# Storage of the low-order weight part in the weight-splitting step of the projection units

A Trainium2 kernel in Tile, reviewed for correctness before it was run.

## The reference

~~~python
import jax, jax.numpy as jnp
from jax import lax
import numpy as np
D_MODEL = 2048
BATCH = 1
SEQ = 256
DEPTH = 2
HEAD_DIM = 64
HALF_DIM = HEAD_DIM // 2
N_MIXERS = 4
N_HEADS_PER_MIXER = 8
MIX_WIDTH = N_MIXERS * N_HEADS_PER_MIXER * HEAD_DIM
IN_COLS = 4 * MIX_WIDTH + N_HEADS_PER_MIXER
N_QK_NORMED = 3
ROPE_THETA = 10000.0
RMS_EPS = 1e-6
Q_BLOCK = 128
DILATED_SEGMENTS = ((128, 1), (512, 4), (2048, 16))
MOBA_BLOCK = 256
MOBA_TOPK = 3
MOBA_Q_CHUNK = 64
NEG = -1e30
SCALE = HEAD_DIM ** -0.5
kernel_name = "hybrid_parallel_heads_dilated_stickbreak_moba_fox"
def rms_norm(x, g):
    xf = x.astype(jnp.float32)
    y = xf * lax.rsqrt(jnp.mean(xf * xf, axis=-1, keepdims=True) + RMS_EPS)
    return y * g.astype(jnp.float32)
def head_rms_norm(t, g):
    return t * lax.rsqrt(jnp.mean(t * t, axis=-1, keepdims=True) + RMS_EPS) * g.astype(jnp.float32)
def rope_tables(seq):
    inv = 1.0 / (ROPE_THETA ** (jnp.arange(0, HEAD_DIM, 2, dtype=jnp.float32) / HEAD_DIM))
    ang = jnp.arange(seq, dtype=jnp.float32)[:, None] * inv[None, :]
    return jnp.cos(ang), jnp.sin(ang)
def apply_rope(t, cos, sin):
    t1, t2 = t[..., :HALF_DIM], t[..., HALF_DIM:]
    return jnp.concatenate([t1 * cos - t2 * sin, t2 * cos + t1 * sin], axis=-1)
def banded_attention(q, k, v, span):
    L = q.shape[-2]
    lead = q.shape[:-2]
    nb = -(-L // Q_BLOCK)
    Lp = nb * Q_BLOCK
    pad = [(0, 0)] * len(lead) + [(0, Lp - L), (0, 0)]
    q, k, v = (jnp.pad(t, pad) for t in (q, k, v))
    qb = q.reshape(*lead, nb, Q_BLOCK, HEAD_DIM)
    kb = k.reshape(*lead, nb, Q_BLOCK, HEAD_DIM)
    vb = v.reshape(*lead, nb, Q_BLOCK, HEAD_DIM)
    zero = jnp.zeros_like(kb[..., :1, :, :])
    kwin = jnp.concatenate([jnp.concatenate([zero, kb[..., :-1, :, :]], axis=-3), kb], axis=-2)
    vwin = jnp.concatenate([jnp.concatenate([zero, vb[..., :-1, :, :]], axis=-3), vb], axis=-2)
    s = jnp.einsum('...nqd,...nkd->...nqk', qb, kwin) * SCALE
    blk = jnp.arange(nb)[:, None]
    qpos = blk * Q_BLOCK + jnp.arange(Q_BLOCK)[None, :]
    kpos = (blk - 1) * Q_BLOCK + jnp.arange(2 * Q_BLOCK)[None, :]
    dist = qpos[:, :, None] - kpos[:, None, :]
    mask = (dist >= 0) & (dist <= span) & (kpos[:, None, :] >= 0)
    s = jnp.where(mask, s, NEG)
    lse = jax.nn.logsumexp(s, axis=-1)
    p = jnp.exp(s - lse[..., None])
    o = jnp.einsum('...nqk,...nkd->...nqd', p, vwin)
    return o.reshape(*lead, Lp, HEAD_DIM)[..., :L, :], lse.reshape(*lead, Lp)[..., :L]
def dilated_attention(q, k, v):
    bsz, nh, seq, hd = q.shape
    outs, lses = [], []
    for window, dil in DILATED_SEGMENTS:
        L = seq // dil
        sub = lambda t: t.reshape(bsz, nh, L, dil, hd).swapaxes(2, 3)
        o, lse = banded_attention(sub(q), sub(k), sub(v), window // dil)
        outs.append(o.swapaxes(2, 3).reshape(bsz, nh, seq, hd))
        lses.append(lse.swapaxes(2, 3).reshape(bsz, nh, seq))
    w = jax.nn.softmax(jnp.stack(lses, axis=0), axis=0)
    return sum(w[i][..., None] * outs[i] for i in range(len(outs)))
def stick_breaking_attention(q, k, v):
    bsz, nh, seq, hd = q.shape
    kpos = jnp.arange(seq)
    def block(i):
        qi = lax.dynamic_slice_in_dim(q, i * Q_BLOCK, Q_BLOCK, axis=2)
        z = jnp.einsum('bhqd,bhkd->bhqk', qi, k) * SCALE
        qpos = i * Q_BLOCK + jnp.arange(Q_BLOCK)
        causal = kpos[None, :] < qpos[:, None]
        log_1mb = jnp.where(causal, jax.nn.log_sigmoid(-z), 0.0)
        after = lax.cumsum(log_1mb, axis=3, reverse=True) - log_1mb
        log_a = jnp.where(causal, jax.nn.log_sigmoid(z) + after, NEG)
        return jnp.einsum('bhqk,bhkd->bhqd', jnp.exp(log_a), v)
    out = lax.map(block, jnp.arange(seq // Q_BLOCK))
    return out.transpose(1, 2, 0, 3, 4).reshape(bsz, nh, seq, hd)
def moba_attention(q, k, v):
    bsz, nh, seq, hd = q.shape
    nblk = -(-seq // MOBA_BLOCK)
    sp = nblk * MOBA_BLOCK
    pad = [(0, 0), (0, 0), (0, sp - seq), (0, 0)]
    kb = jnp.pad(k, pad).reshape(bsz, nh, nblk, MOBA_BLOCK, hd)
    vb = jnp.pad(v, pad).reshape(bsz, nh, nblk, MOBA_BLOCK, hd)
    kmean = jnp.mean(kb, axis=3)
    topk = min(MOBA_TOPK, nblk)
    b_idx = jnp.arange(bsz)[:, None, None, None]
    h_idx = jnp.arange(nh)[None, :, None, None]
    blk_ids = jnp.arange(nblk)
    def chunk(i):
        start = i * MOBA_Q_CHUNK
        qi = lax.dynamic_slice_in_dim(q, start, MOBA_Q_CHUNK, axis=2)
        qpos = start + jnp.arange(MOBA_Q_CHUNK)
        qblk = qpos // MOBA_BLOCK
        gate = jnp.einsum('bhqd,bhnd->bhqn', qi, kmean)
        gate = jnp.where(blk_ids[None, :] < qblk[:, None], gate, NEG)
        _, sel = lax.top_k(gate, topk)
        valid = sel < qblk[None, None, :, None]
        ks = kb[b_idx, h_idx, sel]
        vs = vb[b_idx, h_idx, sel]
        s_sel = jnp.einsum('bhqd,bhqnkd->bhqnk', qi, ks) * SCALE
        s_sel = jnp.where(valid[..., None], s_sel, NEG).reshape(bsz, nh, MOBA_Q_CHUNK, topk * MOBA_BLOCK)
        own = start // MOBA_BLOCK
        k_own = lax.dynamic_index_in_dim(kb, own, axis=2, keepdims=False)
        v_own = lax.dynamic_index_in_dim(vb, own, axis=2, keepdims=False)
        s_own = jnp.einsum('bhqd,bhkd->bhqk', qi, k_own) * SCALE
        own_pos = own * MOBA_BLOCK + jnp.arange(MOBA_BLOCK)
        s_own = jnp.where(own_pos[None, :] <= qpos[:, None], s_own, NEG)
        p = jax.nn.softmax(jnp.concatenate([s_sel, s_own], axis=-1), axis=-1)
        p_sel = p[..., :topk * MOBA_BLOCK].reshape(bsz, nh, MOBA_Q_CHUNK, topk, MOBA_BLOCK)
        p_own = p[..., topk * MOBA_BLOCK:]
        return (jnp.einsum('bhqnk,bhqnkd->bhqd', p_sel, vs)
                + jnp.einsum('bhqk,bhkd->bhqd', p_own, v_own))
    out = lax.map(chunk, jnp.arange(seq // MOBA_Q_CHUNK))
    return out.transpose(1, 2, 0, 3, 4).reshape(bsz, nh, seq, hd)
def forgetting_attention(q, k, v, log_f):
    bsz, nh, seq, hd = q.shape
    cum = lax.cumsum(log_f, axis=2)
    kpos = jnp.arange(seq)
    def block(i):
        qi = lax.dynamic_slice_in_dim(q, i * Q_BLOCK, Q_BLOCK, axis=2)
        fi = lax.dynamic_slice_in_dim(cum, i * Q_BLOCK, Q_BLOCK, axis=2)
        s = jnp.einsum('bhqd,bhkd->bhqk', qi, k) * SCALE + fi[..., :, None] - cum[..., None, :]
        qpos = i * Q_BLOCK + jnp.arange(Q_BLOCK)
        s = jnp.where(kpos[None, :] <= qpos[:, None], s, NEG)
        return jnp.einsum('bhqk,bhkd->bhqd', jax.nn.softmax(s, axis=-1), v)
    out = lax.map(block, jnp.arange(seq // Q_BLOCK))
    return out.transpose(1, 2, 0, 3, 4).reshape(bsz, nh, seq, hd)
def setup_inputs(seed: int = 0) -> dict:
    key = jax.random.key(seed)
    ks = jax.random.split(key, 7)
    x = jax.random.normal(ks[0], (BATCH, SEQ, D_MODEL), jnp.float32)
    norm_gain = 1.0 + 0.02 * jax.random.normal(ks[1], (DEPTH, D_MODEL), jnp.float32)
    w_in = jax.random.normal(ks[2], (DEPTH, D_MODEL, IN_COLS), jnp.float32) * D_MODEL ** -0.5
    q_norm_gain = 1.0 + 0.02 * jax.random.normal(ks[3], (DEPTH, N_QK_NORMED, HEAD_DIM), jnp.float32)
    k_norm_gain = 1.0 + 0.02 * jax.random.normal(ks[4], (DEPTH, N_QK_NORMED, HEAD_DIM), jnp.float32)
    forget_bias = jax.random.uniform(ks[5], (DEPTH, N_HEADS_PER_MIXER), jnp.float32, 1.0, 5.0)
    w_out = jax.random.normal(ks[6], (DEPTH, MIX_WIDTH, D_MODEL), jnp.float32) * MIX_WIDTH ** -0.5
    return {"x": x, "norm_gain": norm_gain, "w_in": w_in, "q_norm_gain": q_norm_gain,
            "k_norm_gain": k_norm_gain, "forget_bias": forget_bias, "w_out": w_out}
def reference(x, norm_gain, w_in, q_norm_gain, k_norm_gain, forget_bias, w_out):
    bsz, seq, _ = x.shape
    cos, sin = rope_tables(seq)
    for layer in range(DEPTH):
        h = rms_norm(x, norm_gain[layer])
        proj = jnp.einsum('bsd,dc->bsc', h, w_in[layer].astype(jnp.float32))
        qkv = proj[..., :3 * MIX_WIDTH].reshape(bsz, seq, 3, N_MIXERS, N_HEADS_PER_MIXER, HEAD_DIM)
        qkv = qkv.transpose(2, 3, 0, 4, 1, 5)
        q, k, v = qkv[0], qkv[1], qkv[2]
        gate = proj[..., 3 * MIX_WIDTH:4 * MIX_WIDTH]
        log_f = jax.nn.log_sigmoid(proj[..., 4 * MIX_WIDTH:]
                                   + forget_bias[layer].astype(jnp.float32)).transpose(0, 2, 1)
        qn, kn = q_norm_gain[layer], k_norm_gain[layer]
        o_a = dilated_attention(apply_rope(head_rms_norm(q[0], qn[0]), cos, sin),
                                apply_rope(head_rms_norm(k[0], kn[0]), cos, sin), v[0])
        o_b = stick_breaking_attention(q[1], k[1], v[1])
        o_c = moba_attention(apply_rope(head_rms_norm(q[2], qn[1]), cos, sin),
                             apply_rope(head_rms_norm(k[2], kn[1]), cos, sin), v[2])
        o_d = forgetting_attention(head_rms_norm(q[3], qn[2]), head_rms_norm(k[3], kn[2]), v[3], log_f)
        y = jnp.stack([o_a, o_b, o_c, o_d], axis=1)
        y = y.transpose(0, 3, 1, 2, 4).reshape(bsz, seq, MIX_WIDTH)
        y = y * jax.nn.silu(gate)
        x = x + jnp.einsum('bsc,cd->bsd', y, w_out[layer].astype(jnp.float32)).astype(x.dtype)
    return x
_drawn_inputs = setup_inputs
def setup_inputs(seed=0):
    import zlib
    import numpy as np
    out = dict(_drawn_inputs(seed))
    spreads = {}
    factors = {'norm_gain': 5.144, 'q_norm_gain': 8.0, 'k_norm_gain': 8.0}
    for name, (base, spread) in spreads.items():
        noise = np.random.default_rng([zlib.crc32(name.encode()), seed]).standard_normal(out[name].shape)
        drawn = base * np.exp(spread * noise) if base else spread * noise
        out[name] = __import__('jax').numpy.asarray(drawn.astype(out[name].dtype))
    for name, factor in factors.items():
        out[name] = (out[name] * factor).astype(out[name].dtype)
    return out
~~~

## The kernel before

This version passed the check below.

Parts that the change does not touch are left out, as marked.

~~~python
import math
from contextlib import ExitStack
import numpy as np
import concourse.bass as bass
import concourse.tile as tile
from concourse import mybir
from concourse._compat import with_exitstack
from concourse.masks import make_identity
F32 = mybir.dt.float32
F32R = mybir.dt.float32r
AF = mybir.ActivationFunctionType
OP = mybir.AluOpType
AX = mybir.AxisListType
P = 128
D_MODEL = 2048
SEQ = 256
DEPTH = 2
HD = 64
NH = 8
MIXW = 2048
KT = D_MODEL // P
CW = 512
NT = SEQ // P
EPS = 1e-6
SCALE = HD ** -0.5
NEG = -1e30
A, B, C, D = range(4)
IN_ORDER = [
# ... lines 29 to 32 left out
FAST = 10
HC = CW // 2
HW = HC + NH // 2
KIND = {"q": 0, "k": 1, "v": 2, "g": 3}
OUT_MIX = [B, A, D, C]
NORM_IDX = {A: 0, C: 1, D: 2}
N_MASK = 384 + 256 + 384
def halved(c):
    return c < len(IN_ORDER) and IN_ORDER[c][2] is not None
def units_of_layer():
    two = [(0, 1), (2, 3)]
    slow = [(c, s, h) for c in range(FAST) for s in range(4) for h in ([(0, 1, 2, 3)] if halved(c) else two)]
    fast = [(c, s, x) for c in range(FAST, len(IN_ORDER)) for s in range(4) for x in range(4)]
    units, slow = slow[:10], slow[10:]
    for c in range(FAST, len(IN_ORDER)):
        units, slow = units + slow[:4], slow[4:]
        for s in range(4):
            units, fast = units + fast[:4] + slow[:1], fast[4:]
            slow = slow[1:]
    units += slow
    o = len(IN_ORDER)
    for c in (0, 1):
        for s in range(3):
            units += [(o + c, s, h) for h in two]
    for c in (0, 1):
        units += [(o + c, 3, h) for h in two]
    for c in (2, 3):
        for s in range(4):
            units += [(o + c, s, h) for h in two]
    return units
LAT = 3.0
class Plan:
    def __init__(self):
        self.clock = {}
        self.ready = {}
        self.last = {}
        self.table = None
    def now(self):
        return self.clock.get("T", 0.0)
    def run(self, eng, cost, outs, ins):
        start = self.clock.get(eng, 0.0)
        for t in ins:
            start = max(start, self.ready.get(t, 0.0))
        for t in outs:
            start = max(start, self.last.get(t, 0.0))
        end = start + cost
        self.clock[eng] = end
        for t in outs:
            self.ready[t] = max(self.ready.get(t, 0.0), end + (LAT if eng == "Q" else 0.13))
        for t in (*outs, *ins):
            self.last[t] = max(self.last.get(t, 0.0), end)
def _tile_of(a):
    t = getattr(a, "tensor", None)
    return None if t is None else t.name
class Engine:
    def __init__(self, plan, eng, name):
        self.plan, self.eng, self.name = plan, eng, name
    def __getattr__(self, op):
        f = getattr(self.eng, op)
        def call(*args, **kw):
            r = f(*args, **kw)
            aps = [a for a in (*args, *kw.values()) if _tile_of(a)]
            outs = [kw[k] for k in ("out", "accum_out") if k in kw]
            if "out" not in kw and args and _tile_of(args[0]):
                outs.insert(0, args[0])
            if self.name == "S":
                self.switch(op, args)
            if not outs:
                return r
            names = {_tile_of(o) for o in outs}
            ins = {_tile_of(a) for a in aps} - names
            if any(a is not o and _tile_of(a) in names for a in aps for o in outs):
                ins |= names
            self.plan.run(self.name, self.cost(op, outs[0], aps, args, kw), names, ins)
            return r
        return call
    def switch(self, op, args):
        want = self.plan.table
        if op == "preload_act_table_set":
            want = args[0]
        elif args[2] == AF.Sigmoid:
            want = "sigmoid_and_others"
        elif args[2] in (AF.Exp, AF.Ln):
            want = "natural_log_exp_and_others"
        if want != self.plan.table:
            self.plan.table = want
            self.plan.clock["S"] = self.plan.clock.get("S", 0.0) + 1.3
    def cost(self, op, out, aps, args, kw):
        n = out.free_size()
        if self.name == "Q":
            return max(0.45, n * 4 * out.shape[0] / 360e3)
        if self.name == "T":
            four = aps[-1].dtype == F32
            if op == "transpose":
                return 0.109
            if "lhsT" in kw and HD in (kw["lhsT"].shape[0], kw["lhsT"].shape[-1]):
                four = four / 2
            return max(n, 256) * 0.000455 if not four else n * 0.00169 * four
        if self.name == "S":
            return (0.39 if "accum_out" in kw else 0.2) + n * 0.00083
        if self.name == "G":
            return 0.19 + n * 0.0021
        if op == "reduce_sum":
            n = max(a.free_size() for a in aps)
        return 0.15 + n * (0.00052 if op in ("tensor_scalar_mul", "tensor_scalar") else 0.00108)
@with_exitstack
def hybrid_kernel(ctx, tc, x_tr, w_all, w_half, gain, qk_gain, f_bias, rope, masks, out):
    nc = tc.nc
    plan = Plan()
    V, S, G, T, Q = (Engine(plan, e, n) for e, n in ((nc.vector, "V"), (nc.scalar, "S"), (nc.gpsimd, "G"),
                                                    (nc.tensor, "T"), (nc.sync, "Q")))
    const = ctx.enter_context(tc.tile_pool(name="const", bufs=1))
    big = ctx.enter_context(tc.tile_pool(name="big", bufs=1))
    lay = ctx.enter_context(tc.tile_pool(name="lay", bufs=1))
    work = ctx.enter_context(tc.tile_pool(name="work", bufs=1))
    sm_p = ctx.enter_context(tc.tile_pool(name="sm", bufs=4))
    ATT, PROJ, WB, WARM = 2, 6, 3, 4
    proj = ctx.enter_context(tc.tile_pool(name="proj", bufs=1, space=bass.MemoryType.PSUM))
    att = ctx.enter_context(tc.tile_pool(name="att", bufs=1, space=bass.MemoryType.PSUM))
    dram = ctx.enter_context(tc.tile_pool(name="dram", bufs=1, space=bass.MemoryType.DRAM))
    ctx.enter_context(tc.manual_schedule())
    slots = dict(q=2, k=2, v=2, tmp=6, gs=4, qt=1, p=2, be=1, pt=1, o=4, wh=WB, wl=WB, raw=3, rows=2, xT=4, ys=8)
    rings = {t: (work, [None] * n) for t, n in slots.items()}
    rings["att"] = (att, [None] * ATT)
    rings["proj"] = (proj, [None] * PROJ)
    LU = units_of_layer()
    UNITS = [(l, *u) for l in range(DEPTH) for u in LU]
    NU = len(UNITS)
    NI = len(IN_ORDER)
    raw, wh, wl = {}, {}, {}
    def fast(c):
        return FAST <= c < NI
    loads = {"raw": [], "rows": []}
    for u, (l, c, s, h) in enumerate(UNITS):
        if not fast(c):
            loads["raw"].append(u)
        elif h == 0:
            loads["rows"].append(u)
    def free(tag):
        return any(t is None or t in left for t in rings[tag][1])
    def fetch(limit):
        while True:
            some = [(q[0], tag) for tag, q in loads.items() if q and q[0] < limit and free(tag)]
            if not some:
                return
            u, tag = min(some)
            loads[tag].pop(0)
            load(u)
    def load(u):
        l, c, s, h = UNITS[u]
        w = c - sum(halved(k) for k in range(c))
        if fast(c):
            t = raw[l, c, s] = new("rows", (P, 4, CW), f"rows{u}")
            Q.dma_start(t, w_all[l, w, s])
            spawn(differences(l, c, s), True)
            return
        t = raw[u] = new("raw", (P, len(h), HW if halved(c) else CW), f"raw{u}")
        if halved(c):
            Q.dma_start(t, w_half[l, IN_ORDER[c][2], s])
        elif u == 0:
            for i in h:
                Q.dma_start(t[:, i, :], w_all[l, w, s, :, i, :])
                Q.dma_start(xt[0][:, i, :], x_tr[0, :, i, :])
                if i == 0:
                    Q.dma_start(gain_sb, gain)
        else:
            Q.dma_start(t, w_all[l, w, s, :, h[0]:h[-1] + 1, :])
        if 0 < u < KT // 2:
            Q.dma_start(xt[u // 2][:, 2 * (u % 2):2 * (u % 2) + 2, :], x_tr[u])
    dif = {}
    def differences(l, c, s):
        r = raw[l, c, s]
        yield gp(r, xT=1)
        a = dif[l, c, s, 1] = new("xT", (P, 4, SEQ), f"da{l}_{c}_{s}")
        av = a.rearrange("p (n j) k -> p n j k", n=2)
        G.tensor_sub(av, r[:, :, SEQ:].rearrange("p (n j) k -> p n j k", n=2),
                     r[:, 0:2, :].rearrange("p j (n k) -> p n j k", n=2))
        yield gp(r, xT=1)
        b = dif[l, c, s, 2] = new("xT", (P, 4, SEQ), f"db{l}_{c}_{s}")
        G.tensor_sub(b[:, 0:2, :], r[:, 2:4, SEQ:], a[:, 0:2, :])
        G.tensor_sub(b[:, 2:4, :], r[:, 2:4, 0:SEQ], b[:, 0:2, :])
        if (c, s) == (NI - 1, 3):
            flags.add((l, "dif"))
    def split(u):
        if u >= NU:
            return
        l, c, s, h = UNITS[u]
        if fast(c):
            src = raw[l, c, s]
            if h == 0:
                src = src[:, :, 0:SEQ]
            elif h == 3:
                src = src[:, 2:4, SEQ:]
            else:
                while (l, c, s, h) not in dif:
                    advance()
                src = dif[l, c, s, h]
        else:
            src = raw[u]
        a = new("wh", src.shape, f"wh{u}", F32R)
        b = new("wl", src.shape, f"wl{u}", F32R)
        if u == 0:
            split_x(0, 0, ((a[:, 0, :], b[:, 0, :], src[:, 0, :]), (a[:, 1, :], b[:, 1, :], src[:, 1, :])))
        else:
            S.activation(a, src, AF.Copy)
            V.tensor_sub(b, src, a)
        wh[u], wl[u] = a, b
        if not fast(c):
            done(raw.pop(u))
        elif h in (1, 2):
            done(dif.pop((l, c, s, h)))
        elif h == 3:
            done(raw.pop((l, c, s)))
    ident = const.tile([P, P], F32, name="ident")
    ones = const.tile([P, SEQ], F32, name="ones")
    rope_sb = const.tile([P, 2, NT, HD], F32, name="rope_sb")
    mask_sb = const.tile([P, N_MASK], F32, name="mask_sb")
    gain_sb = const.tile([P, DEPTH, KT], F32, name="gain_sb")
    fb_sb = const.tile([NH, DEPTH], F32, name="fb_sb")
    xt = [None] * 4
    xh, xl = ([big.tile([P, 2, SEQ], F32R, name=f"x{n}{k}") for k in range(KT // 2)] for n in "hl")
    xd = dram.tile([KT // 2, P, 2, SEQ], F32, name="xd")
    def part(tiles, k):
        return tiles[k // 2][:, k % 2, :]
    dil_m = mask_sb[:, 0:384]
    cau_m = mask_sb[:, 384:640]
    str_m = mask_sb[:, 640:1024]
    flags = set()
    xuses = {}
    def used_x(c):
        xuses[c] -= 1
        if not xuses[c]:
            done(xt[c])
    forms = {}
    def split_x(l, pr, weights=()):
        while not free("tmp"):
            advance()
        c, i0 = pr // 2, 2 * (pr % 2)
        g = new("tmp", (P, 2, SEQ), f"xg{l}{pr}")
        gs = [slice(i, i + 1) for i in range(2)] if weights else [slice(0, 2)]
        for i in range(2):
            if weights:
                a, b, r = weights[i]
                S.activation(a, r, AF.Copy)
            V.tensor_scalar_mul(g[:, i, :], xt[c][:, i0 + i, :], gain_sb[:, l, 2 * pr + i:2 * pr + i + 1])
            if weights:
                S.activation(xh[pr][:, i, :], g[:, i, :], AF.Copy)
                V.tensor_sub(b, r, a)
                V.tensor_sub(xl[pr][:, i, :], g[:, i, :], xh[pr][:, i, :])
        if not weights:
            S.activation(xh[pr], g, AF.Copy)
            V.tensor_sub(xl[pr], g, xh[pr])
        flags.update((l, "x", 2 * pr + i) for i in range(2))
        used_x(c)
        forms[l, pr] = g
        if pr % 2:
            spawn(token_forms(l, c))
    def token_forms(l, s):
        g0, g1 = forms.pop((l, 2 * s)), forms.pop((l, 2 * s + 1))
        t0, t1 = slice(0, P), slice(P, SEQ)
        yield gp(g0, g1)
        G.tensor_add(g1[:, :, t1], g0[:, :, t1], g1[:, :, t1])
        G.tensor_sub(g0[:, :, t1], g0[:, :, t0], g0[:, :, t1])
        G.tensor_sub(g0[:, :, t0], g1[:, :, t1], g0[:, :, t0])
        G.tensor_sub(g1[:, :, t0], g1[:, :, t0], g0[:, :, t0])
        yield vs(g0, g1, ys=2)
        a = new("ys", (P, 4, SEQ), f"fh{l}{s}", F32R)
        b = new("ys", (P, 4, SEQ), f"fl{l}{s}", F32R)
        for n, g in enumerate((g0, g1)):
            S.activation(a[:, 2 * n:2 * n + 2, :], g, AF.Copy)
            V.tensor_sub(b[:, 2 * n:2 * n + 2, :], g, a[:, 2 * n:2 * n + 2, :])
            done(g)
        forms[l, s, "ab"] = (a, b)
        flags.add((l, "form", s))
    def rsqrt_of(y, v, a):
        S.activation(a, v, AF.Ln)
        S.activation(y, a, AF.Exp, scale=-0.5)
        V.scalar_tensor_tensor(a, y, -0.5, v, op0=OP.mult, op1=OP.mult)
        V.tensor_mul(a, a, y)
        V.scalar_tensor_tensor(y, a, 1.5, y, op0=OP.add, op1=OP.mult)
    tasks = []
    PAIRS = 2
    res = {"pairs": 0}
    TOL = 0.3
    BEHIND = (2.0, 3.0)
    behind = [0.0]
    def spawn(g, first=False):
        at = sum(t[2] for t in tasks) if first else len(tasks)
        tasks.insert(at, [g, None, first])
    def run_tasks():
        moved = False
        for t in list(tasks):
            behind[0] = BEHIND[t[2]]
            while t[1] is None or t[1]():
                moved = True
                try:
                    t[1] = next(t[0])
                except StopIteration:
                    tasks.remove(t)
                    break
        return moved
    def advance():
        if not run_tasks():
            plan.clock["T"] = plan.now() + 0.2
            assert plan.now() < 5000, [t[0].__name__ for t in tasks]
    def coming(names, tol):
        return all(plan.ready.get(n, 0.0) <= plan.now() + tol for n in names)
    def pe(*aps, **need):
        names = [_tile_of(a) for a in aps]
        return lambda: coming(names, 0.0) and room(0.0, **need)
    def vs(*aps, **need):
        names = [_tile_of(a) for a in aps]
        return lambda: (coming(names, TOL) and room(TOL, **need)
                        and all(plan.clock.get(e, 0.0) <= plan.now() + behind[0] for e in "VS"))
    def gp(*aps, **need):
        names = [_tile_of(a) for a in aps]
        return lambda: (coming(names, TOL) and room(TOL, **need)
                        and plan.clock.get("G", 0.0) <= plan.now() + 3.0)
    def new(tag, shape, name, dtype=F32):
        pool, slots = rings[tag]
        free = [i for i, t in enumerate(slots) if t is None or t in left]
        i = min(free, key=lambda i: plan.last.get(slots[i], 0.0))
        t = pool.tile(list(shape), dtype, tag=f"{tag}{i}", name=name, bufs=1)
        plan.last[_tile_of(t)] = plan.last.get(slots[i], 0.0)
        slots[i] = _tile_of(t)
        return t
    def done(*ts):
        left.update(_tile_of(t) for t in ts)
    def room(tol, **need):
        now = plan.now() + tol
        return all(sum(t is None or t in left and plan.last.get(t, 0.0) <= now for t in rings[tag][1]) >= n
                   for tag, n in need.items())
    left = set()
    def bank(name, shape=(P, CW)):
        return new("att", shape, name)
    rr = {}
    def add_square(k, l):
        src = xt[k // 2][:, 2 * (k % 2):2 * (k % 2) + 2, :]
        if k == 0:
            rr["acc"] = lay.tile([P, 2, SEQ], F32, tag="acc", name=f"acc{l}")
            S.activation(rr["acc"], src, AF.Square)
        else:
            sq = new("tmp", (P, 2, SEQ), f"xsq{l}{k}")
            S.activation(sq, src, AF.Square)
            G.tensor_add(rr["acc"], rr["acc"], sq)
            done(sq)
        used_x(k // 2)
    def token_scale(l):
        acc = rr["acc"]
        a = new("tmp", (P, SEQ), f"xss{l}")
        V.tensor_add(a, acc[:, 0, :], acc[:, 1, :])
        yield pe(a, att=1)
        ps = bank(f"rb_ps{l}")
        T.matmul(ps[:, 0:SEQ], lhsT=ones[:, 0:P], rhs=a, start=True, stop=True)
        yield vs(ps, tmp=2)
        v = new("tmp", (P, SEQ), f"rv{l}")
        V.tensor_scalar(v, ps[:, 0:SEQ], 1.0 / D_MODEL, EPS, op0=OP.mult, op1=OP.add)
        done(ps)
        rb = lay.tile([P, SEQ], F32, tag="rb", name=f"rb{l}", bufs=1)
        rsqrt_of(rb, v, a)
        done(v, a)
        dg = new("tmp", (P, NT, P), f"dg{l}")
        r = lay.tile([P, 2, NT], F32, tag="r", name=f"r{l}", bufs=2)
        V.tensor_mul(dg, rb.rearrange("p (t q) -> p t q", t=NT), ident.unsqueeze(1).to_broadcast([P, NT, P]))
        V.reduce_sum(r[:, 0, :], dg, axis=AX.X)
        done(dg)
        V.tensor_mul(r[:, 1, :], r[:, 0, :], r[:, 0, :])
        rr[l] = (r, rb)
    def first_scale():
        for k in range(KT // 2):
            yield vs(xt[k // 2], tmp=1)
            add_square(k, 0)
        yield vs(rr["acc"], tmp=1)
        yield from token_scale(0)
    tabs = {}
    def rope_tables(l):
        yield vs(tmp=1)
        gk = new("tmp", (P, 2, 2, 2, HD), f"qkg{l}")
        gd = lay.tile([P, 2, HD], F32, tag="gd", name=f"gd{l}")
        Q.dma_start(gk, qk_gain[l, :, 0:2])
        Q.dma_start(gd, qk_gain[l, :, 2, :, 0])
        yield vs(gk)
        tb = lay.tile([P, 2, 2, 2, NT, HD], F32, tag="tabs", name=f"tabs{l}", bufs=1)
        for n in range(2):
            for j in range(2):
                for a in range(2):
                    g = gk[:, n, j, a, :].unsqueeze(1).to_broadcast([P, NT, HD])
                    G.tensor_mul(tb[:, n, j, a], rope_sb[:, a], g)
        done(gk)
        tabs[l] = (gd, tb)
    st = {}
    def get(l, m):
        return st.setdefault((l, m), {})
    def evac_fast(l, kind, m, ps):
        nm = f"{kind}{l}{m}"
        yield vs(*ps, tmp=2, **{kind: 1})
        x = new(kind, (P, NT, CW), nm)
        t = new("tmp", (P, 2, SEQ), f"fs{nm}")
        p1 = new("tmp", (P, SEQ), f"fp{nm}")
        lo, hi = slice(0, SEQ), slice(SEQ, CW)
        S.activation(p1, ps[0][:, lo], AF.Copy)
        V.tensor_add(x[:, 0, lo], ps[0][:, hi], p1)
        V.tensor_add(t[:, 0, :], ps[2][:, lo], p1)
        V.tensor_add(t[:, 1, :], ps[1][:, hi], t[:, 0, :])
        V.tensor_add(x[:, 1, lo], ps[2][:, hi], t[:, 1, :])
        V.tensor_add(x[:, 1, hi], ps[1][:, lo], t[:, 1, :])
        V.tensor_add(t[:, 0, :], ps[1][:, lo], t[:, 0, :])
        V.tensor_add(x[:, 0, hi], ps[3][:, lo], t[:, 0, :])
        done(*ps, t, p1)
# ... lines 442 to 449 left out
    def evac_qk(l, m, j, half, ps, fx=None):
# ... lines 451 to 465 left out
        if half == 0:
            s["f"] = lay.tile([P, NT, NH], F32, tag="fl", name=f"fl{l}")
        ss = sm_p.tile([P, NT, nh], F32, tag="ss", name=f"ss{nm}")
        src = ps or [fx[:, t, :] for t in range(NT)]
        heads = [a[:, 0:nh * HD].rearrange("p (h d) -> p h d", h=nh) for a in src]
        for t in range(NT):
            yield vs(src[t], tmp=1)
            sq = new("tmp", (P, nh, HD), f"sq{nm}{t}")
            S.activation(sq, heads[t], AF.Square)
# ... lines 475 to 481 left out
        v = sm_p.tile([P, NT, nh], F32, tag="vv", name=f"vv{nm}")
        V.tensor_mul(v, ss, r2)
        V.tensor_scalar(v, v, 1.0 / HD, EPS, op0=OP.mult, op1=OP.add)
        f = sm_p.tile([P, NT, nh], F32, tag="ff", name=f"ff{nm}")
        rsqrt_of(f, v, sm_p.tile([P, NT, nh], F32, tag="fa", name=f"fa{nm}"))
        V.tensor_mul(f, f, r1)
        if half is not None:
            for t in range(NT):
                V.tensor_scalar_mul(s["f"][:, t, hs], ps[t][:, HC:HW], r[:, 0, t:t + 1])
# ... lines 491 to 495 left out
        n = NORM_IDX[m]
        if fx is not None:
            x = fx.rearrange("p t (h d) -> p t h d", h=NH)
        elif h0 == 0:
# ... lines 500 to 571 left out
    def forget(l):
# ... lines 573 to 590 left out
        rows = dram.tile([NH, SEQ], F32, name=f"rows{l}")
# ... lines 592 to 599 left out
        cum = lay.tile([P, NT, NH], F32, tag="cum", name=f"cum{l}")
# ... lines 601 to 604 left out
    def pair(l, m, hp):
# ... lines 606 to 671 left out
        else:
            mx = sm_p.tile([P, 4], F32, tag="mx", name=f"mx{nm}")
            de = sm_p.tile([P, 4], F32, tag="de", name=f"de{nm}")
# ... lines 675 to 721 left out
    def attention(l, m):
        yield lambda: all(k in get(l, m) for k in "qkv") and (m != D or (l, "cum") in rr)
        for hp in range(4):
            yield lambda: res["pairs"] < PAIRS
# ... lines 726 to 764 left out
    def fast_unit(u):
        l, c, s, x = UNITS[u]
        a, b = wh.pop(u), wl.pop(u)
        if (l, c) not in banks:
            while not room(1e9, proj=4):
                advance()
            banks[l, c] = [new("proj", (P, CW), f"pj{l}_{c}_{i}") for i in range(4)]
        ps = banks[l, c]
        while (l, "form", s) not in flags:
            advance()
        t0, t1 = slice(0, P), slice(P, SEQ)
# ... lines 776 to 792 left out
        if x == 3 and c == NI - 1:
            done(*forms.pop((l, s, "ab")))
            if s == 3:
                flags.add((l, "dead"))
        if x == 3 and s == 3:
            kind, m, _ = IN_ORDER[c]
            spawn(evac_fast(l, kind, m, banks.pop((l, c))), True)
            if kind == "v":
                spawn(attention(l, m))
    def unit(u):
        l, c, s, h = UNITS[u]
        a, b = wh.pop(u), wl.pop(u)
        out_c = c >= len(IN_ORDER)
        key = (l, c)
        if key not in banks:
            while not room(1e9, proj=2):
                advance()
            banks[key] = [new("proj", (P, CW), f"pj{l}_{c}_{i}") for i in range(2)]
        ps = banks[key]
        steps = []
        for j, kt in enumerate(h):
            if j % 2 == 0 or not halved(c):
                run_tasks()
            first = s == 0 and kt == 0
# ... lines 817 to 819 left out
            else:
                k = 4 * s + kt
            while (l, "y" if out_c else "x", k) not in flags:
                advance()
            if out_c:
                hi, lo = (t[:, kt, :] for t in get(l, OUT_MIX[s])["y"])
            else:
                hi, lo = part(xh, k), part(xl, k)
            if out_c or IN_ORDER[c][0] == "g" or IN_ORDER[c][1] == B and IN_ORDER[c][0] != "v":
                if u == NU - 1:
                    steps.append((a, b, j, hi, lo))
# ... lines 831 to 856 left out
        if s == 3 and h[-1] == 3:
            ps = banks.pop(key)
            if out_c:
                spawn(out_chunk(l, c - len(IN_ORDER), ps), True)
# ... lines 861 to 883 left out
    LA_SPLIT = 2
    for u in range(NU):
# ... lines 886 to 901 left out
        if u % len(LU) == 16:
            spawn(reload(l))
        (fast_unit if fast(c) else unit)(u)
    while tasks:
        advance()
# ... lines 907 to 960 left out
def kernel(**inputs):
# ... lines 962 to 965 left out
    for name, a in _layout(**inputs).items():
        arrays[f"in_{name}_dram"] = a
        args.append(nc.dram_tensor(f"in_{name}_dram", a.shape, mybir.dt.from_np(a.dtype), kind="ExternalInput").ap())
    args.append(nc.dram_tensor("out_0_dram", (KT // 2, P, 2, SEQ), F32, kind="ExternalOutput").ap())
    with tile.TileContext(nc) as tc:
        hybrid_kernel(tc, *args)
    r = _run(nc, [arrays], core_ids=[0])
    return np.ascontiguousarray(r.results[0]["out_0_dram"].transpose(3, 0, 2, 1)).reshape(1, SEQ, D_MODEL)
~~~

## The change

Each weight unit is split into a rounded float32r high part and a float32r low part before the matmuls. For ordinary units the raw weights are not needed once the low part exists, so the change puts the low part in the SBUF slot of the raw tile and takes no separate `wl` slot. The subtraction then works in place, and the `raw` ring entry is renamed to the new tile so that it is freed when the unit's matmuls are done. Unit 0 and the fast units keep their own `wl` slots.

~~~diff
--- before.py
+++ after.py
@@ -229,17 +229,26 @@
                 src = dif[l, c, s, h]
         else:
             src = raw[u]
         a = new("wh", src.shape, f"wh{u}", F32R)
-        b = new("wl", src.shape, f"wl{u}", F32R)
+        if fast(c) or u == 0:
+            b = new("wl", src.shape, f"wl{u}", F32R)
         if u == 0:
             split_x(0, 0, ((a[:, 0, :], b[:, 0, :], src[:, 0, :]), (a[:, 1, :], b[:, 1, :], src[:, 1, :])))
         else:
             S.activation(a, src, AF.Copy)
+            if not fast(c):
+                pool, sl = rings["raw"]
+                i = sl.index(_tile_of(src))
+                b = pool.tile(list(src.shape), F32R, tag=f"raw{i}", name=f"wl{u}", bufs=1)
+                sl[i] = _tile_of(b)
+                del raw[u]
             V.tensor_sub(b, src, a)
         wh[u], wl[u] = a, b
+        if u == 0:
+            done(raw.pop(u))
         if not fast(c):
-            done(raw.pop(u))
+            pass
         elif h in (1, 2):
             done(dif.pop((l, c, s, h)))
         elif h == 3:
             done(raw.pop((l, c, s)))
~~~

## The check

The check is the build for the chip, then a run in the instruction-level simulator with its race detector on. The run must end, and the outputs must be finite and agree with the reference within bounds. The ways it can end:

A. it passes
B. a data race: two accesses to the same memory (SBUF, PSUM or DRAM) that nothing orders, a PSUM bank conflict among them
C. a semaphore race: a wait that different increments can meet, or an increment or clear that is not ordered with a wait and can change what the wait sees
D. deadlock or hang: instructions wait on each other for ever, whether the build finds the cycle, the simulator stops, or the run times out
E. NaN or inf turns up in an output or on the way
F. wrong values: finite, but they differ from the reference by more than the check allows
G. a read of memory that was never written or still holds another tile's data, or an access out of bounds
H. the build refuses the kernel: no space, an operand or instruction that the hardware rules do not allow, or a check of the builder such as low-precision accumulation
I. the chip stops the program with an error

## The review, before the run

The place that deserves the least trust is the new allocation for units that are neither fast nor unit 0:

`b = pool.tile(list(src.shape), F32R, tag=f"raw{i}", name=f"wl{u}", bufs=1)` followed by `V.tensor_sub(b, src, a)`.

**Who owns slot `raw{i}`.** `i = sl.index(_tile_of(src))` picks the slot that `src` occupies. The tag has `bufs=1`, so there is exactly one buffer. `src` was first written by `Q.dma_start(t, w_all[...])` and owns it. `b` is a separate tile object of the same tag, not a view of `src`.

Tile gives `b` its slot at its first write, which is the `tensor_sub`. That needs `src` to be released, and a tile's release depends on every instruction that accesses it. The accessors of `src` are the DMA, `S.activation(a, src, AF.Copy)` and this same `tensor_sub`.

The chain for unit 1, the first on this path, is:
- `tensor_sub` needs a slot for `wl1`.
- That slot needs the release of `raw1`.
- That release needs `tensor_sub`, which reads `raw1`.

One instruction waits on itself. A spare buffer would break the cycle, but `bufs=1` leaves none. `manual_schedule` fixes the order and cannot place a release between an instruction's read and its own write.

**Why the earlier version had no such cycle.** `new` took only slots whose tile was `None` or in `left`. `done(raw.pop(u))` came after the `tensor_sub`, so the next writer of `raw{i}` was always a later DMA. The change bypasses `new`. Its edit `sl[i] = _tile_of(b)` updates only the kernel's own bookkeeping; Tile's ownership does not see it.

**Would the arithmetic be legal in place?** Yes. Shapes match, both dtypes are four bytes, and input and output would start at the same address. By the Trainium skill's "VectorE: DVE Perf Modes", `tensor_tensor` has no 2-port mode, so the two-halves overlap hazard does not apply. Passing `src` itself as the output, or a retyped view of it, would be the natural form. Two tiles of a one-buffer tag are not that.

**Ring pressure.** `raw` has 3 slots. In steady state units u, u+1 and u+2 can all keep low parts there with `LA_SPLIT = 2`. Then `load(u+3)` can start only after `unit(u)` marks its `b` done. If `fetch` precedes `split` in the omitted loop body, this costs only overlap. If it follows, `raw[u]` raises a KeyError during tracing, before any scheduling. This is a second, smaller doubt.

**Checked and found safe.**
- Unit 0: `b` comes from the `wl` ring, and `done(raw.pop(u))` still runs once, after `split_x` has emitted its reads.
- Fast units: `wl` is allocated as before, and the `dif` and `raw` releases are unchanged.
- Bookkeeping: `del raw[u]` replaces the pop. `src` never enters `left`, but its ring entry is overwritten, so no slot is lost there.
- Size: non-fast shapes are (2, 512) or (4, 260) per partition, and `b` has the shape of `src`. Space does not grow.
- PSUM: `proj` and `att` banks are untouched.
- Semaphores: Tile generates all of them, and no manual wait is added.
- Numerics: high and low parts have the same values as before.

**Other outcomes.** A pass would need Tile to accept the handover of the slot inside one instruction, and nothing shown supports that.

Chances: A 0.11, B 0.02, C 0.01, D 0.68, E 0.01, F 0.02, G 0.07, H 0.07, I 0.01.

Forecast: D

## The result

The version deadlocked.

~~~text
DeadlockException: Deadlock detected!
Tile wl1_145 (needed by I-146, InstTensorTensor from kernel.py::93) is waiting for a slot of tag 'raw1' of pool 'work' (bufs=1); all of that tag's slots are held by raw1_124.
If the tiles on a line above must be live at the same time, raise bufs= for their tag or give some of them another tag.
  line 979, in kernel: with tile.TileContext(nc) as tc:
~~~

## Why

The fault is the allocation that the change adds to `split`, together with the next instruction:

`b = pool.tile(list(src.shape), F32R, tag=f"raw{i}", name=f"wl{u}", bufs=1)`
`V.tensor_sub(b, src, a)`

`i = sl.index(_tile_of(src))` selects the tag that `src` already occupies. That tag has `bufs=1`, so it has one slot.

**Code order for unit 1.** `units_of_layer` starts with `slow[:10]`, so unit 1 is an ordinary unit. In `load`, `raw` has three empty slots. Unit 0 takes tag `raw0` and unit 1 takes tag `raw1`, because `new` picks the first of equally old free slots.

1. The holder comes first. The tile named `raw1` gets its slot when the `Q.dma_start` in `load` first writes it.
2. `S.activation(a, src, AF.Copy)` reads it.
3. `wl1` is declared on tag `raw1`. This takes no slot, because a slot is given at the first write.
4. The waiter comes last. `V.tensor_sub(b, src, a)` is the first write of `wl1` and the last read of the unit's raw tile.

The waiter needs a slot, and the only one is held by the raw tile. That tile is released only after all its accessors, and the waiter is one of them. The cycle is one instruction long.

The tool's text fits: `Tile wl1_145 (needed by I-146, InstTensorTensor from kernel.py::93) is waiting for a slot of tag 'raw1' of pool 'work' (bufs=1); all of that tag's slots are held by raw1_124.` The trace points at the `with tile.TileContext(nc) as tc:` line, where leaving the context schedules the kernel.

The kernel's own records cannot prevent this. `sl[i] = _tile_of(b)` renames an entry in `rings`, and `del raw[u]` drops a Python dictionary entry. Neither ends a tile's hold on its slot. In the version before, `new` reused a `raw` slot only after `done(raw.pop(u))`, which followed the subtraction, so the next writer of the slot came after every reader of the old tile.

**Lines that play no part.** For unit 0, the `wl` allocation and the moved `done(raw.pop(u))` act as before. The fast units' path through `wl` and `dif` is unchanged.

**Repair.** No repair is shown. The smallest one with evidence behind it restores the earlier lines in `split`: `b = new("wl", src.shape, f"wl{u}", F32R)` for every unit, and `done(raw.pop(u))` after the subtraction. That version passed. It removes the cause, because the output then has a slot of its own.

Two other routes are not run:
- Giving the `raw` tags a second buffer would break this cycle, as the tool's hint suggests. It would also add SBUF space beyond either version, since the change leaves the `wl` ring in place for unit 0 and the fast units.
- Keeping one tile, with the subtraction writing through an F32R view of `src`, would still take no `wl` slot for ordinary units. It needs a retyped view that no shown line uses, and that tile must be marked done only after the unit's matmuls.

The evidence does not settle whether either route would pass. Nor does it show whether another fault lies behind this one, since the build stopped here. The message does not print why `raw1_124` is unreleased. That step comes from reading the code.

## On a chip

Nothing reaches a chip, because the build stops. The wait belongs to Tile's slot bookkeeping, and nothing shown suggests that the in-place arithmetic itself would fail: the Trainium skill's page "VectorE: DVE Perf Modes" gives `tensor_tensor` no 2-port mode, which is the mode whose overlap harm it describes. No run of an in-place form of this subtraction is shown.

## The review in hindsight

The review named the cause, and its forecast D was right. The step that decided it was to set the tag of `b` beside `bufs=1` and to see that one `tensor_sub` both needs the slot and holds it through its read of `src`: "One instruction waits on itself." It also picked unit 1 as the first to fail, as the tool's `wl1` confirms.

Two points were weaker. The sentence "`manual_schedule` fixes the order and cannot place a release between an instruction's read and its own write" states a behaviour of `manual_schedule` that nothing printed describes. The argument did not need it, because the release depends on the reader under any order. The KeyError doubt was left open. The exception comes from the `with tile.TileContext(nc) as tc:` line, where scheduling follows tracing, which suggests that tracing had already ended without one.

## What to carry to other kernels

When a change reuses a buffer by declaring a new tile on the old tile's tag, find the first write of the new tile and the last read of the old one. If they are the same instruction and the tag has one buffer, the build deadlocks, however the kernel's own ring lists are renamed. Reuse in place calls for the same tile, while two tiles of one single-buffer tag need every access of the first to come before the first write of the second.
